# Transformer block: forgetting attention, gated spatial mixing, convolutional FFN, RMSNorm

A Trainium2 kernel in Tile, and a series of changes to it. Each change is traced through the code, then its result is given.

The kernel keeps almost every matmul operand as a high and a low F32R part and sums three or four products per pair, mostly in PSUM. It projects the normalised input in token-major blocks and in q/k blocks, runs the spatial gate, and then runs eight attention heads of four row-block pairs each, with the row minimum of the negated logits as the softmax shift. `sg_out` and the loop over `wo` add the two halves of the output projection to the residual `hT`, after which 22 feed-forward slices pass through `up` and `down`. Nearly all SBUF tiles come from the pool `big`, where the tags "G", "H", "A", "raw" and others are reused by successive phases. Tile orders the engines and DMAs by tracking accesses to tiles, and a tile waits for a slot of its tag until an earlier holder has been used for the last time.

## The reference

~~~python
import jax, jax.numpy as jnp
from jax import lax
import numpy as np
D_MODEL = 1024
BATCH = 1
SEQ = 1024
DEPTH = 1
MIX_WIDTH = D_MODEL
ATT_WIDTH = MIX_WIDTH // 2
GMLP_WIDTH = MIX_WIDTH - ATT_WIDTH
ATT_HEAD_DIM = 64
N_ATT_HEADS = ATT_WIDTH // ATT_HEAD_DIM
N_GMLP_GROUPS = 8
GMLP_GROUP_DIM = GMLP_WIDTH // N_GMLP_GROUPS
CHUNK = 128
Q_BLOCK = 128
D_FF = 2816
CONV_WIDTH = 3
EPS = 1e-6
Q_END = ATT_WIDTH
K_END = 2 * ATT_WIDTH
V_END = 3 * ATT_WIDTH
U_END = V_END + GMLP_WIDTH
G_END = U_END + GMLP_WIDTH
IN_COLS = G_END + N_ATT_HEADS
kernel_name = "fox_gmlp_convffn_hybrid"
def rmsnorm(x, gain):
    xf = x.astype(jnp.float32)
    y = xf * lax.rsqrt(jnp.mean(xf * xf, axis=-1, keepdims=True) + EPS)
    return y.astype(x.dtype) * gain
def forgetting_attention(q, k, v, log_f):
    B, S, H, Dh = q.shape
    nb = S // Q_BLOCK
    c = jnp.cumsum(log_f, axis=1)
    c_k = c.transpose(0, 2, 1)[:, :, None, :]
    key_pos = jnp.arange(S)
    qb = q.reshape(B, nb, Q_BLOCK, H, Dh).transpose(1, 0, 2, 3, 4)
    cb = c.reshape(B, nb, Q_BLOCK, H).transpose(1, 0, 3, 2)
    pb = key_pos.reshape(nb, Q_BLOCK)
    scale = Dh ** -0.5
    def block(args):
        qi, ci, pi = args
        logits = jnp.einsum('bqhd,bkhd->bhqk', qi, k).astype(jnp.float32) * scale
        logits = logits + ci[..., None] - c_k
        causal = pi[:, None] >= key_pos[None, :]
        logits = jnp.where(causal, logits, -jnp.inf)
        p = jax.nn.softmax(logits, axis=-1).astype(v.dtype)
        return jnp.einsum('bhqk,bkhd->bqhd', p, v)
    out = lax.map(block, (qb, cb, pb))
    return out.transpose(1, 0, 2, 3, 4).reshape(B, S, H * Dh)
def chunked_spatial_gating(u, vg, v_gain, w_s, b_s):
    B, S, G, Dg = u.shape
    nc = S // CHUNK
    vg = rmsnorm(vg, v_gain.reshape(G, Dg))
    vc = vg.reshape(B, nc, CHUNK, G, Dg)
    w = w_s * jnp.tril(jnp.ones((CHUNK, CHUNK), dtype=w_s.dtype))
    mixed = jnp.einsum('gij,bnjgd->bnigd', w, vc) + b_s.T[None, None, :, :, None]
    return (u * mixed.reshape(B, S, G, Dg)).reshape(B, S, G * Dg)
def conv_ffn(x, w_up, conv_w, conv_b, w_down):
    h = x @ w_up
    h = lax.conv_general_dilated(
        h, conv_w[:, None, :], window_strides=(1,),
        padding=[(CONV_WIDTH - 1, 0)],
        dimension_numbers=('NWC', 'WIO', 'NWC'),
        feature_group_count=h.shape[-1]) + conv_b
    a, g = jnp.split(h, 2, axis=-1)
    return (jax.nn.silu(g) * a) @ w_down
def setup_inputs(seed: int = 0) -> dict:
    key = jax.random.key(seed)
    ks = jax.random.split(key, 16)
    f32 = jnp.float32
    x = jax.random.normal(ks[0], (BATCH, SEQ, D_MODEL), f32)
    norm_mix_g = 1.0 + 0.02 * jax.random.normal(ks[1], (DEPTH, D_MODEL), f32)
    w_in = jax.random.normal(ks[2], (DEPTH, D_MODEL, IN_COLS), f32) * D_MODEL ** -0.5
    b_forget = 2.0 + 0.5 * jax.random.normal(ks[3], (DEPTH, N_ATT_HEADS), f32)
    gmlp_norm_g = 1.0 + 0.02 * jax.random.normal(ks[4], (DEPTH, GMLP_WIDTH), f32)
    w_spatial = jax.random.normal(ks[5], (DEPTH, N_GMLP_GROUPS, CHUNK, CHUNK), f32) * CHUNK ** -0.5
    b_spatial = 1.0 + 0.1 * jax.random.normal(ks[6], (DEPTH, N_GMLP_GROUPS, CHUNK), f32)
    w_out = jax.random.normal(ks[7], (DEPTH, MIX_WIDTH, D_MODEL), f32) * MIX_WIDTH ** -0.5
    norm_ffn_g = 1.0 + 0.02 * jax.random.normal(ks[8], (DEPTH, D_MODEL), f32)
    w_up = jax.random.normal(ks[9], (DEPTH, D_MODEL, 2 * D_FF), f32) * D_MODEL ** -0.5
    conv_w = jax.random.normal(ks[10], (DEPTH, CONV_WIDTH, 2 * D_FF), f32) * CONV_WIDTH ** -0.5
    conv_b = 0.01 * jax.random.normal(ks[11], (DEPTH, 2 * D_FF), f32)
    w_down = jax.random.normal(ks[12], (DEPTH, D_FF, D_MODEL), f32) * D_FF ** -0.5
    norm_final_g = 1.0 + 0.02 * jax.random.normal(ks[13], (D_MODEL,), f32)
    return {"x": x, "norm_mix_g": norm_mix_g, "w_in": w_in, "b_forget": b_forget,
            "gmlp_norm_g": gmlp_norm_g, "w_spatial": w_spatial, "b_spatial": b_spatial,
            "w_out": w_out, "norm_ffn_g": norm_ffn_g, "w_up": w_up, "conv_w": conv_w,
            "conv_b": conv_b, "w_down": w_down, "norm_final_g": norm_final_g}
def reference(x, norm_mix_g, w_in, b_forget, gmlp_norm_g, w_spatial, b_spatial,
              w_out, norm_ffn_g, w_up, conv_w, conv_b, w_down, norm_final_g):
    B, S, _ = x.shape
    h = x
    for layer in range(DEPTH):
        xn = rmsnorm(h, norm_mix_g[layer])
        proj = xn @ w_in[layer]
        q = proj[..., :Q_END].reshape(B, S, N_ATT_HEADS, ATT_HEAD_DIM)
        k = proj[..., Q_END:K_END].reshape(B, S, N_ATT_HEADS, ATT_HEAD_DIM)
        v = proj[..., K_END:V_END].reshape(B, S, N_ATT_HEADS, ATT_HEAD_DIM)
        log_f = jax.nn.log_sigmoid(
            (proj[..., G_END:] + b_forget[layer]).astype(jnp.float32))
        att = forgetting_attention(q, k, v, log_f)
        uv = jax.nn.gelu(proj[..., V_END:G_END])
        u = uv[..., :GMLP_WIDTH].reshape(B, S, N_GMLP_GROUPS, GMLP_GROUP_DIM)
        vg = uv[..., GMLP_WIDTH:].reshape(B, S, N_GMLP_GROUPS, GMLP_GROUP_DIM)
        sg = chunked_spatial_gating(u, vg, gmlp_norm_g[layer], w_spatial[layer], b_spatial[layer])
        mix = jnp.concatenate([att, sg], axis=-1)
        h = h + mix @ w_out[layer]
        h = h + conv_ffn(rmsnorm(h, norm_ffn_g[layer]), w_up[layer], conv_w[layer],
                         conv_b[layer], w_down[layer])
    return rmsnorm(h, norm_final_g)
_drawn_inputs = setup_inputs
def setup_inputs(seed=0):
    import zlib
    import numpy as np
    out = dict(_drawn_inputs(seed))
    spreads = {}
    factors = {'norm_mix_g': 3.543,
     'gmlp_norm_g': 8.0,
     'norm_ffn_g': 4.552,
     'conv_b': 22.153,
     'norm_final_g': 7.537}
    for name, (base, spread) in spreads.items():
        noise = np.random.default_rng([zlib.crc32(name.encode()), seed]).standard_normal(out[name].shape)
        drawn = base * np.exp(spread * noise) if base else spread * noise
        out[name] = __import__('jax').numpy.asarray(drawn.astype(out[name].dtype))
    for name, factor in factors.items():
        out[name] = (out[name] * factor).astype(out[name].dtype)
    return out
~~~

## The kernel

This version passes the check below.

~~~python
from contextlib import ExitStack
import concourse.bass as bass
import concourse.tile as tile
from concourse import mybir
from concourse.masks import make_identity
from concourse._compat import with_exitstack
F32 = mybir.dt.float32
F32R = mybir.dt.float32r
BF16 = mybir.dt.bfloat16
AF = mybir.ActivationFunctionType
ALU = mybir.AluOpType
AX = mybir.AxisListType
P = 128
EPS = 1e-6
BIG = 3.0e38
NFF = 22
C_G1, C_G2, C_GF, C_BS, C_CW = 0, 8, 16, 24, 32
C_CB = C_CW + 44 * 3
C_N = C_CB + 44
@with_exitstack
def block_kernel(ctx: ExitStack, tc: tile.TileContext, xT, xtok, wtm, wqk, wf, cpk, bfv,
                 ggain, wsp, wout, wup, wdn, outT):
    nc = tc.nc
    act, dve, pool, pe, sp = nc.scalar, nc.vector, nc.gpsimd, nc.tensor, nc.sync
    cst = ctx.enter_context(tc.tile_pool(name="cst", bufs=1))
    sml = ctx.enter_context(tc.tile_pool(name="sml", bufs=8))
    big = ctx.enter_context(tc.tile_pool(name="big", bufs=1))
    drm = ctx.enter_context(tc.tile_pool(name="drm", bufs=1, space=bass.MemoryType.DRAM))
    psd = ctx.enter_context(tc.tile_pool(name="psd", bufs=2, space=bass.MemoryType.PSUM))
    psb = ctx.enter_context(tc.tile_pool(name="psb", bufs=4, space=bass.MemoryType.PSUM))
    uid = [0]
    def nm(s):
        uid[0] += 1
        return f"{s}_{uid[0]}"
    BUFS = {"x1": 4, "x2": 4, "t3": 1, "t2": 1, "t01": 1, "pt": 3, "V": 4, "H": 4, "G": 4, "A": 2,
            "whl": 2, "raw": 3}
    def sb(tag, shape, dt=F32):
        return big.tile(shape, dt, tag=tag, bufs=BUFS[tag], name=nm(tag))
    def bank():
        return psb.tile([P, 512], F32, tag="b", name=nm("pb"))
    def dbl():
        return psd.tile([P, 1024], F32, tag="d", name=nm("pd"))
    def f32(ap):
        return ap.bitcast(F32)
    cp = cst.tile([P, C_N], F32, name="cp")
    sp.dma_start(out=cp, in_=cpk)
    g1 = cp[:, C_G1:C_G1 + 8]
    g2 = cp[:, C_G2:C_G2 + 8]
    gf = cp[:, C_GF:C_GF + 8]
    bs = cp[:, C_BS:C_BS + 8]
    eps = cst.tile([P, 1], F32, name="eps")
    one = cst.tile([P, 1], F32, name="one")
    lim = cst.tile([P, 1], F32, name="lim")
    dve.memset(eps, EPS)
    dve.memset(one, 1.0)
    dve.memset(lim, BIG)
    ident = cst.tile([P, P], F32, name="ident")
    make_identity(nc, ident)
    identb = cst.tile([P, P], BF16, name="identb")
    dve.tensor_copy(identb, ident)
    maskb = cst.tile([P, P], BF16, name="maskb")
    pool.memset(maskb, 0.0)
    pool.affine_select(out=maskb, in_=maskb, pattern=[[-1, P]], compare_op=ALU.is_ge,
                       fill=BIG, base=0, channel_multiplier=1)
    ones = cst.tile([P, P], F32R, name="ones")
    pool.memset(f32(ones), 1.0)
    bf_sb = cst.tile([8, 1], F32, name="bf_sb")
    rstd1 = cst.tile([P, 8], F32, name="rstd1")
    ss1 = cst.tile([P, 8], F32, name="ss1")
    ncq = cst.tile([P, 8, 8], F32, name="ncq")
    qd = drm.tile([8, 2, 64, 1024], F32, name="qd")
    kd = drm.tile([8, 2, 64, 1024], F32, name="kd")
    rbd = drm.tile([8, P], F32, name="rbd")
    ncd = drm.tile([8, 1024], F32, name="ncd")
    XTAG = [("x1", "x1"), ("x1", "x1"), ("x2", "x2"), ("x2", "x2"), ("t3",), ("t2",), ("t01", "pt"), ("pt", "pt")]
    def xtile(k):
        if len(XTAG[k]) == 1:
            t = sb(XTAG[k][0], [P, 2, 1024], F32R)
            return t[:, 0, :], t[:, 1, :]
        return tuple(sb(g, [P, 1024], F32R) for g in XTAG[k])
    X = [None] * 8
    def load_x(k):
        xr = sb("raw", [P, 1024])
        X[k] = xtile(k)
        parts = [(0, 512), (512, 1024)] if k == 0 else [(0, 1024)]
        for a, b in parts:
            sp.dma_start(out=xr[:, a:b], in_=xT[k * P:(k + 1) * P, a:b])
        for a, b in parts:
            act.activation(X[k][0][:, a:b], xr[:, a:b], AF.Copy, scale=g1[:, k:k + 1])
            dve.scalar_tensor_tensor(out=X[k][1][:, a:b], in0=xr[:, a:b], scalar=g1[:, k:k + 1],
                                     in1=f32(X[k][0][:, a:b]), op0=ALU.mult, op1=ALU.subtract)
    def split_w(src, hl, hi_eng="act", lo_eng="dve"):
        h, l = hl
        if hi_eng == "act":
            act.copy(h, src)
        elif hi_eng == "pool":
            pool.tensor_copy(h, src)
        else:
            dve.tensor_copy(h, src)
        eng = dve if lo_eng == "dve" else pool
        eng.tensor_tensor(out=l, in0=src, in1=f32(h), op=ALU.subtract)
    def tm_block(bi, first, evac):
        d0, d1 = dbl(), dbl()
        banks = [bank() for _ in range(4)] + [d0[:, 0:512], d0[:, 512:1024],
                                              d1[:, 0:512], d1[:, 512:1024]]
        for kk in range(4):
            if first:
                load_x(2 * kk)
            wr = sb("raw", [P, 2, 512])
            whl = sb("whl", [P, 2, 2, 512], F32R)
            if first and kk == 0:
                for j in range(2):
                    sp.dma_start(out=wr[:, j, :], in_=wtm[bi, kk, :, j, :])
                    split_w(wr[:, j, :], (whl[:, 0, j, :], whl[:, 1, j, :]))
            else:
                sp.dma_start(out=wr, in_=wtm[bi, kk])
                split_w(wr, (whl[:, 0], whl[:, 1]))
            if first:
                load_x(2 * kk + 1)
            for j in range(2):
                k = 2 * kk + j
                for tt in range(8):
                    xs = slice(tt * P, (tt + 1) * P)
                    pe.matmul(banks[tt], X[k][0][:, xs], whl[:, 0, j, :], start=(k == 0), stop=False)
                    pe.matmul(banks[tt], X[k][0][:, xs], whl[:, 1, j, :], start=False, stop=False)
                    pe.matmul(banks[tt], X[k][1][:, xs], whl[:, 0, j, :], start=False, stop=(k == 7))
        for tt in range(8):
            evac(tt, banks[tt])
    def rstd_pass():
        for c in range(4):
            xa = sb("A", [P, 2, 1024])
            sp.dma_start(out=xa, in_=xtok[2 * c * P:(2 * c + 2) * P, :].rearrange("(j p) d -> p j d", p=P))
            for j in range(2):
                tt = 2 * c + j
                act.activation(xa[:, j, :], xa[:, j, :], AF.Square, accum_out=ss1[:, tt:tt + 1])
        act.activation(rstd1, ss1, AF.Sqrt, bias=eps[:, 0:1], scale=1.0 / 1024)
        dve.reciprocal(rstd1, rstd1)
    vgt = []
    def evac_vg(tt, ps):
        if tt % 4 == 0:
            vgt.append(sb("G", [P, 4, 512]))
        act.activation(vgt[tt // 4][:, tt % 4, :], ps, AF.Gelu_apprx_tanh, scale=rstd1[:, tt:tt + 1])
    ut = []
    def evac_u(tt, ps):
        if tt % 4 == 0:
            ut.append(sb("A", [P, 4, 512]))
        act.activation(ut[tt // 4][:, tt % 4, :], ps, AF.Gelu_apprx_tanh, scale=rstd1[:, tt:tt + 1])
    V = []
    def evac_v(tt, ps):
        if tt % 2 == 0:
            V.append(sb("V", [P, 2, 8, 2, 64], F32R))
        v = V[tt // 2]
        p3 = ps.rearrange("p (h d) -> p h d", h=8)
        act.activation(v[:, tt % 2, :, 0, :], p3, AF.Copy, scale=rstd1[:, tt:tt + 1])
        dve.scalar_tensor_tensor(out=v[:, tt % 2, :, 1, :], in0=p3, scalar=rstd1[:, tt:tt + 1],
                                 in1=f32(v[:, tt % 2, :, 0, :]), op0=ALU.mult, op1=ALU.subtract)
    pend = []
    tm_block(0, True, lambda tt, ps: pend.append((tt, ps)))
    rstd_pass()
    for tt, ps in pend:
        evac_vg(tt, ps)
    vgs = [None] * 4
    def gate_norm():
        gms = cst.tile([P, 64], F32, name="gms")
        gg = sb("raw", [P, 512])
        sp.dma_start(out=gg, in_=ggain.to_broadcast((P, 512)))
        for hf in range(2):
            sq = sb("G", [P, 4, 512])
            pool.tensor_tensor(out=sq, in0=vgt[hf], in1=vgt[hf], op=ALU.mult)
            dve.tensor_reduce(out=gms[:, hf * 32:(hf + 1) * 32],
                              in_=sq.rearrange("p t (g d) -> p (t g) d", d=64), axis=AX.X, op=ALU.add)
        act.activation(gms, gms, AF.Sqrt, bias=eps[:, 0:1], scale=1.0 / 64)
        dve.reciprocal(gms, gms)
        for c in range(4):
            vgs[c] = sb("H", [P, 2, 2, 8, 64], F32R)
        for hf in range(2):
            v3 = vgt[hf].rearrange("p t (g d) -> p (t g) d", d=64)
            dve.tensor_tensor(out=v3, in0=v3,
                              in1=gms[:, hf * 32:(hf + 1) * 32].unsqueeze(2).to_broadcast((P, 32, 64)),
                              op=ALU.mult)
            pool.tensor_tensor(out=vgt[hf], in0=vgt[hf], in1=gg.unsqueeze(1).to_broadcast((P, 4, 512)),
                               op=ALU.mult)
            for c in range(4):
                src = vgt[hf][:, :, c * P:(c + 1) * P].rearrange("p t (g d) -> p g t d", g=2)
                h = vgs[c][:, 0, :, hf * 4:hf * 4 + 4, :]
                l = vgs[c][:, 1, :, hf * 4:hf * 4 + 4, :]
                act.copy(h, src)
                dve.tensor_tensor(out=l, in0=src, in1=f32(h), op=ALU.subtract)
    gate_norm()
    tm_block(1, False, evac_u)
    rb = sb("G", [P, 1024])
    pst = bank()
    pe.transpose(pst[0:8, 0:P], rstd1, ident)
    rbt = sb("raw", [8, P])
    dve.tensor_copy(rbt, pst[0:8, 0:P])
    sp.dma_start(out=rbd, in_=rbt)
    sp.dma_start(out=rb, in_=rbd.rearrange("a b -> (a b)").unsqueeze(0).to_broadcast((P, 1024)))
    tm_block(2, False, evac_v)
    def forget():
        wf_sb = sb("raw", [P, 8, 8])
        sp.dma_start(out=wf_sb, in_=wf)
        sp.dma_start(out=bf_sb, in_=bfv)
        wf_hl = sb("raw", [P, 8, 64], F32R)
        pool.memset(f32(wf_hl), 0.0)
        dve.tensor_copy(wf_hl[:, :, 0:8], wf_sb)
        dve.tensor_tensor(out=wf_hl[:, :, 32:40], in0=wf_sb, in1=f32(wf_hl[:, :, 0:8]), op=ALU.subtract)
        z = sb("raw", [8, 1024])
        e = sb("raw", [8, 1024])
        for hf in range(2):
            ts_ = slice(hf * 512, hf * 512 + 512)
            ps = bank()
            for k in range(8):
                for s in range(2):
                    pe.matmul(ps[0:64, :], wf_hl[:, k, :], X[k][s][:, ts_], start=(k == 0 and s == 0),
                              stop=(k == 7 and s == 1))
            act.copy(z[:, ts_], ps[32:40, :])
            dve.tensor_tensor(out=z[:, ts_], in0=ps[0:8, :], in1=z[:, ts_], op=ALU.add)
        dve.tensor_tensor(out=z, in0=z, in1=rb[0:8, :], op=ALU.mult)
        dve.tensor_scalar(out=z, in0=z, scalar1=bf_sb[:, 0:1], scalar2=None, op0=ALU.add)
        dve.scalar_tensor_tensor(out=e, in0=z, scalar=-1.0, in1=z, op0=ALU.mult, op1=ALU.max)
        act.activation(e, e, AF.Exp, scale=-1.0)
        act.activation(e, e, AF.Ln, bias=one[0:8, 0:1])
        dve.tensor_scalar(out=z, in0=z, scalar1=-1.0, scalar2=0.0, op0=ALU.mult, op1=ALU.max)
        dve.tensor_tensor(out=z, in0=z, in1=e, op=ALU.add)
        dve.tensor_tensor_scan(out=e, data0=z, data1=z, initial=0.0, op0=ALU.add, op1=ALU.bypass)
        sp.dma_start(out=ncd, in_=e)
        ps = bank()
        for tt in range(8):
            pe.transpose(ps[:, tt * 8:(tt + 1) * 8], e[:, tt * P:(tt + 1) * P], ident[0:8, 0:8])
        dve.tensor_copy(ncq, ps[:, 0:64])
    forget()
    sgT = [None] * 4
    def spatial():
        wr = sb("raw", [P, 8, P])
        sp.dma_start(out=wr, in_=wsp)
        pool.affine_select(out=wr, in_=wr, pattern=[[0, 8], [1, P]], compare_op=ALU.is_ge,
                           fill=0.0, base=0, channel_multiplier=-1)
        ws = sb("whl", [P, 2, 8, P], F32R)
        split_w(wr, (ws[:, 0], ws[:, 1]))
        for g in range(8):
            c, j = g // 2, g % 2
            ps = bank()
            pe.matmul(ps, ws[:, 0, g, :], vgs[c][:, 0, j], start=True, stop=False)
            pe.matmul(ps, ws[:, 0, g, :], vgs[c][:, 1, j], start=False, stop=False)
            pe.matmul(ps, ws[:, 1, g, :], vgs[c][:, 0, j], start=False, stop=True)
            for hf in range(2):
                u3 = ut[hf][:, :, g * 64:(g + 1) * 64]
                dve.scalar_tensor_tensor(out=u3, in0=ps[:, hf * 256:(hf + 1) * 256].rearrange("p (t d) -> p t d", d=64),
                                         scalar=bs[:, g:g + 1], in1=u3, op0=ALU.add, op1=ALU.mult)
        for c in range(4):
            sgT[c] = sb("G", [P, 2, 1024], F32R)
            for hf in range(2):
                ps = bank()
                for t in range(4):
                    pe.transpose(ps[:, t * P:(t + 1) * P], ut[hf][:, t, c * P:(c + 1) * P], ident)
                o = slice(hf * 512, hf * 512 + 512)
                act.copy(sgT[c][:, 0, o], ps)
                dve.tensor_tensor(out=sgT[c][:, 1, o], in0=ps, in1=f32(sgT[c][:, 0, o]), op=ALU.subtract)
    def qk_proj(p):
        for w in range(2):
            wr = sb("raw", [P, 1024])
            sp.dma_start(out=wr, in_=wqk[2 * p + w])
            whl = sb("whl", [P, 2, 1024], F32R)
            split_w(wr, (whl[:, 0], whl[:, 1]))
            ps = dbl()
            for k in range(8):
                ks = slice(k * P, (k + 1) * P)
                for wi, xi in ((0, 0), (0, 1), (1, 0)):
                    for hf in range(2):
                        o = slice(hf * 512, hf * 512 + 512)
                        pe.matmul(ps[:, o], whl[:, wi, ks], X[k][xi][:, o], start=(k == 0 and wi == 0 and xi == 0),
                                  stop=(k == 7 and wi == 1))
            st = sb("H", [P, 2, 1024])
            dve.scalar_tensor_tensor(out=st[:, 1, :], in0=ps, scalar=(-0.125 if w == 0 else 1.0), in1=rb,
                                     op0=ALU.mult, op1=ALU.mult)
            act.copy(st[:, 0, :].bitcast(F32R), st[:, 1, :])
            pool.tensor_tensor(out=st[:, 1, :], in0=st[:, 1, :], in1=st[:, 0, :], op=ALU.subtract)
            dst = qd if w == 0 else kd
            for j in range(2):
                sp.dma_start(out=dst[2 * p + j].rearrange("s d t -> d s t"), in_=st[j * 64:(j + 1) * 64])
    qk_proj(0)
    spatial()
    for p in range(1, 4):
        qk_proj(p)
    attT = [None] * 4
    hT = [None] * 4
    TTAG = ["t01", "t01", "t2", "t3"]
    def att_head(h, order=(0, 1, 2, 3)):
        p, hh = h // 2, h % 2
        A, B = sb("x1", [P, 1024], F32R), sb("x1", [P, 1024], F32R)
        nck, B2 = sb("x2", [P, 1024]), sb("x2", [P, 1024], F32R)
        sp.dma_start(out=f32(A), in_=qd[h].rearrange("s d t -> (s d) t"))
        sp.dma_start(out=f32(B), in_=kd[h].rearrange("s d t -> (s d) t"))
        sp.dma_start(out=nck, in_=ncd[h:h + 1, :].to_broadcast((P, 1024)))
        sp.dma_start(out=f32(B2[0:64, :]), in_=kd[h, 1])
        sp.dma_start(out=f32(B2[64:128, :]), in_=kd[h, 0])
        if hh == 0:
            attT[p] = sb("A" if p < 2 else "G", [P, 2, 1024], F32R)
        po = None
        for i in order:
            w1, w2 = (2 * i + 1) * P, (2 * i + 2) * P
            tp = sb(TTAG[i], [P, w1 + w2])
            tj = (tp[:, 0:w1], tp[:, w1:w1 + w2])
            if i < 2:
                pd = dbl()
                pss = (pd[:, 0:512], pd[:, 512:1024])
            for jj in range(2):
                j = 2 * i + jj
                n = (j + 1) * P
                ps = pss[jj] if i < 2 else dbl()
                qs = slice(j * P, (j + 1) * P)
                t = tj[jj]
                pool.tensor_scalar(out=t, in0=nck[:, 0:n], scalar1=-1.0, scalar2=ncq[:, j, h:h + 1],
                                   op0=ALU.mult, op1=ALU.add)
                for c in range(0, n, 512):
                    e = min(n, c + 512)
                    last = e == n
                    pe.matmul(ps[:, c:e], A[:, qs], B[:, c:e], start=True, stop=False)
                    pe.matmul(ps[:, c:e], A[:, qs], B2[:, c:e], start=False, stop=not last)
                    if last:
                        pe.matmul(ps[:, n - P:n], identb, maskb, start=False, stop=True)
                mn = sml.tile([P, 1], F32, tag="mn", name=nm("mn"))
                rs = sml.tile([P, 1], F32, tag="rs", name=nm("rs"))
                dve.tensor_tensor_reduce(out=t, in0=ps[:, 0:n], in1=t, scale=1.0, scalar=lim[:, 0:1],
                                         op0=ALU.add, op1=ALU.min, accum_out=mn)
                act.activation(t, t, AF.Exp, bias=mn[:, 0:1], scale=-1.0, accum_out=rs)
                dve.reciprocal(rs, rs)
                pool.tensor_scalar(out=t, in0=t, scalar1=rs[:, 0:1], scalar2=1.0, op0=ALU.mult, op1=ALU.mult)
            if i % 2 == 0:
                po = bank()
            oc = (i % 2) * 256
            for k0 in range(0, 2 * i + 2, 2):
                pt = sb("pt", [P, 2, 512], F32R)
                ptr = bank()
                diag = k0 == 2 * i
                blocks = [(k0, 0, 0), (k0, 1, 128)] + ([(k0 + 1, 1, 256)] if diag else
                                                      [(k0 + 1, 0, 256), (k0 + 1, 1, 384)])
                w = 384 if diag else 512
                for k, jj, c in blocks:
                    pe.transpose(ptr[:, c:c + P], tj[jj][:, k * P:(k + 1) * P], ident)
                act.copy(pt[:, 0, 0:w], ptr[:, 0:w])
                dve.tensor_tensor(out=pt[:, 1, 0:w], in0=ptr[:, 0:w], in1=f32(pt[:, 0, 0:w]), op=ALU.subtract)
                for k in (k0, k0 + 1):
                    lhs = V[k // 2][:, k % 2, h, :, :].rearrange("p s d -> p (s d)")
                    half = k == 2 * i + 1
                    o = (k - k0) * 256
                    n = 128 if half else 256
                    oo = oc + (128 if half else 0)
                    for s in range(2):
                        pe.matmul(po[:, oo:oo + n], lhs, pt[:, s, o:o + n], start=(k == 0 and s == 0),
                                  stop=(s == 1 and half))
            if i % 2 == 1:
                hf = i // 2
                o = slice(hf * 512, hf * 512 + 512)
                r = slice(hh * 64, hh * 64 + 64)
                tm = sb("raw", [P, 512])
                act.copy(tm[r], po[64:128, :])
                dve.tensor_tensor(out=tm[r], in0=po[0:64, :], in1=tm[r], op=ALU.add)
                act.copy(attT[p][r, 0, o], tm[r])
                pool.tensor_tensor(out=attT[p][r, 1, o], in0=tm[r], in1=f32(attT[p][r, 0, o]), op=ALU.subtract)
    def sg_out(dp):
        wr = sb("raw", [P, 2, 512])
        sp.dma_start(out=wr, in_=wout[1, dp])
        whl = sb("whl", [P, 2, 2, 512], F32R)
        split_w(wr, (whl[:, 0], whl[:, 1]), "act", "pool")
        hT[dp] = sb("H", [P, 2, 1024])
        sp.dma_start(out=hT[dp], in_=xT[2 * dp * P:(2 * dp + 2) * P, :].rearrange("(j p) t -> p j t", p=P))
        for j in range(2):
            for hf in range(2):
                o = slice(hf * 512, hf * 512 + 512)
                ps = bank()
                for k in range(4):
                    ks = slice(k * P, (k + 1) * P)
                    pe.matmul(ps, whl[:, 0, j, ks], sgT[k][:, 0, o], start=(k == 0), stop=False)
                    pe.matmul(ps, whl[:, 0, j, ks], sgT[k][:, 1, o], start=False, stop=False)
                    pe.matmul(ps, whl[:, 1, j, ks], sgT[k][:, 0, o], start=False, stop=(k == 3))
                dve.tensor_tensor(out=hT[dp][:, j, o], in0=ps, in1=hT[dp][:, j, o], op=ALU.add)
    FILL = {}
    for h in range(8):
        att_head(h)
        if h == 3:
            for c in range(4):
                sg_out(c)
    xn = [None] * 8
    wo = []
    for dp in range(4):
        wr = sb("raw", [P, 2, 512])
        sp.dma_start(out=wr, in_=wout[0, dp])
        whl = sb("whl" if dp < 2 else "V", [P, 2, 2, 512], F32R)
        split_w(wr, (whl[:, 0], whl[:, 1]), "act", "pool")
        wo.append(whl)
    def row_rstd(acc, hl, rrow, n):
        act.copy(hl[0], acc)
        dve.tensor_tensor(out=hl[1], in0=acc, in1=f32(hl[0]), op=ALU.subtract)
        ps = bank()
        pe.matmul(ps[:, 0:n], ones, hl[0], start=True, stop=False)
        pe.matmul(ps[:, 0:n], ones, hl[1], start=False, stop=True)
        act.activation(rrow, ps[:, 0:n], AF.Sqrt, bias=eps[:, 0:1], scale=1.0 / 1024)
        dve.reciprocal(rrow, rrow)
    nt = sb("G", [P, 4, 512])
    nt2 = sb("G", [P, 4, 512], F32R)
    for hf in range(2):
        o = slice(hf * 512, hf * 512 + 512)
        acc = nt[:, hf, :]
        for D in range(8):
            dp, j = D // 2, D % 2
            ps = bank()
            for k in range(4):
                ks = slice(k * P, (k + 1) * P)
                pe.matmul(ps, wo[dp][:, 0, j, ks], attT[k][:, 0, o], start=(k == 0), stop=False)
                pe.matmul(ps, wo[dp][:, 0, j, ks], attT[k][:, 1, o], start=False, stop=False)
                pe.matmul(ps, wo[dp][:, 1, j, ks], attT[k][:, 0, o], start=False, stop=(k == 3))
            hv = hT[dp][:, j, o]
            dve.tensor_tensor(out=hv, in0=ps, in1=hv, op=ALU.add)
            if D == 0:
                act.activation(acc, hv, AF.Square)
            else:
                act.activation(nt[:, 2, :], hv, AF.Square)
                dve.tensor_tensor(out=acc, in0=acc, in1=nt[:, 2, :], op=ALU.add)
        rrow = nt[:, hf, :]
        row_rstd(acc, (nt2[:, 2 * hf, :], nt2[:, 2 * hf + 1, :]), rrow, 512)
        for D in range(8):
            if hf == 0:
                xn[D] = xtile(D)
            hv = hT[D // 2][:, D % 2, o]
            tmp = sb("raw", [P, 512])
            dve.scalar_tensor_tensor(out=tmp, in0=hv, scalar=g2[:, D:D + 1], in1=rrow, op0=ALU.mult, op1=ALU.mult)
            act.copy(xn[D][0][:, o], tmp)
            eng = dve if D % 2 else pool
            eng.tensor_tensor(out=xn[D][1][:, o], in0=tmp, in1=f32(xn[D][0][:, o]), op=ALU.subtract)
    acts = [None] * NFF
    wds = [None] * NFF
    def up(i):
        ca = sb("A", [P, 2, 1024])
        whls = []
        for s in range(2):
            wr = sb("raw", [P, 1024])
            sp.dma_start(out=wr, in_=wup[i, s])
            whl = sb("V", [P, 2, 1024], F32R)
            split_w(wr, (whl[:, 0], whl[:, 1]), "act", "pool")
            whls.append(whl)
        pss = [dbl(), dbl()]
        def mm(s, k, hf):
            ks = slice(k * P, (k + 1) * P)
            o = slice(hf * 512, hf * 512 + 512)
            for wi, xi in ((0, 0), (0, 1), (1, 0)):
                pe.matmul(pss[s][:, o], whls[s][:, wi, ks], xn[k][xi][:, o], start=(k == 0 and wi == 0 and xi == 0),
                          stop=(k == 7 and wi == 1))
        def conv(s):
            ps = pss[s]
            ch = s * NFF + i
            c = ca[:, s, :]
            w = [cp[:, C_CW + ch * 3 + t:C_CW + ch * 3 + t + 1] for t in range(3)]
            act.activation(c, ps, AF.Identity, bias=cp[:, C_CB + ch:C_CB + ch + 1], scale=w[2])
            dve.scalar_tensor_tensor(out=c[:, 1:1024], in0=ps[:, 0:1023], scalar=w[1], in1=c[:, 1:1024],
                                     op0=ALU.mult, op1=ALU.add)
            dve.scalar_tensor_tensor(out=c[:, 2:1024], in0=ps[:, 0:1022], scalar=w[0], in1=c[:, 2:1024],
                                     op0=ALU.mult, op1=ALU.add)
        if i == 0:
            for hf in range(2):
                for s in range(2):
                    for k in range(8):
                        mm(s, k, hf)
            conv(0)
            conv(1)
        else:
            for s in range(2):
                for k in range(8):
                    for hf in range(2):
                        mm(s, k, hf)
                conv(s)
        act.activation(ca[:, 1, :], ca[:, 1, :], AF.Silu)
        dve.tensor_tensor(out=ca[:, 0, :], in0=ca[:, 0, :], in1=ca[:, 1, :], op=ALU.mult)
        a = sb("G", [P, 2, 1024], F32R)
        acts[i] = a
        split_w(ca[:, 0, :], (a[:, 0, :], a[:, 1, :]))
        wr = sb("raw", [P, 1024])
        sp.dma_start(out=wr, in_=wdn[i * P:(i + 1) * P, :])
        whl = sb("whl", [P, 2, 1024], F32R)
        split_w(wr, (whl[:, 0], whl[:, 1]), "act", "pool")
        wds[i] = whl
    def down(i0, hfs=(0, 1), after=None):
        ffs = (i0, i0 + 1)
        order = [(D, hf) for D in range(8) for hf in hfs]
        for D, hf in order:
            o = slice(hf * 512, hf * 512 + 512)
            ds_ = slice(D * P, (D + 1) * P)
            ps = bank()
            n = 0
            for f in ffs:
                for wi, xi in ((0, 0), (0, 1), (1, 0)):
                    pe.matmul(ps, wds[f][:, wi, ds_], acts[f][:, xi, o], start=(n == 0), stop=(n == 5))
                    n += 1
            hv = hT[D // 2][:, D % 2, o]
            dve.tensor_tensor(out=hv, in0=ps, in1=hv, op=ALU.add)
            if after is not None:
                after(D, hf, hv)
    up(0)
    up(1)
    for g in range(NFF // 2):
        if g + 1 < NFF // 2:
            up(2 * g + 2)
        if g < NFF // 2 - 1:
            down(2 * g)
            up(2 * g + 3)
    nt = sb("V", [P, 4, 512])
    nt2 = sb("V", [P, 4, 512], F32R)
    for hf in range(2):
        o = slice(hf * 512, hf * 512 + 512)
        acc = nt[:, hf, :]
        def after(D, hf, hv):
            if D == 0:
                act.activation(acc, hv, AF.Square)
            else:
                act.activation(nt[:, 2, :], hv, AF.Square)
                dve.tensor_tensor(out=acc, in0=acc, in1=nt[:, 2, :], op=ALU.add)
        down(NFF - 2, (hf,), after)
        row_rstd(acc, (nt2[:, 2 * hf, :], nt2[:, 2 * hf + 1, :]), acc, 512)
        for D in range(8):
            hv = hT[D // 2][:, D % 2, o]
            dve.scalar_tensor_tensor(out=hv, in0=hv, scalar=gf[:, D:D + 1], in1=acc, op0=ALU.mult, op1=ALU.mult)
            sp.dma_start(out=outT[D * P:(D + 1) * P, o], in_=hv)
def layouts(inp):
    import numpy as np
    g = {n: np.asarray(a) for n, a in inp.items()}
    x = g["x"][0]
    w_in = g["w_in"][0]
    kp = w_in.reshape(8, P, 2568)
    tm = np.stack([kp[:, :, 2048:2560], kp[:, :, 1536:2048], kp[:, :, 1024:1536]])
    tm = tm.reshape(3, 4, 2, P, 512).transpose(0, 1, 3, 2, 4)
    qk = np.stack([kp[:, :, (b % 2) * 512 + (b // 2) * P:(b % 2) * 512 + (b // 2 + 1) * P] for b in range(8)])
    qk = qk.transpose(0, 2, 1, 3).reshape(8, P, 1024)
    wf = kp[:, :, 2560:2568].transpose(1, 0, 2)
    cw = g["conv_w"][0].reshape(3, 44, P).transpose(2, 1, 0).reshape(P, 132)
    cb = g["conv_b"][0].reshape(44, P).T
    col = lambda v: v.reshape(8, P).T
    cpk = np.concatenate([col(g["norm_mix_g"][0]), col(g["norm_ffn_g"][0]), col(g["norm_final_g"]),
                          g["b_spatial"][0].T, cw, cb], axis=1)
    wo = g["w_out"][0].reshape(2, 4, P, 4, 2, P).transpose(0, 3, 2, 4, 1, 5).reshape(2, 4, P, 2, 512)
    wu = g["w_up"][0].reshape(8, P, 2, NFF, P).transpose(3, 2, 1, 0, 4).reshape(NFF, 2, P, 1024)
    r = {"xT": x.T, "xtok": x, "wtm": tm, "wqk": qk, "wf": wf, "cpk": cpk,
         "bfv": g["b_forget"][0].reshape(8, 1), "ggain": g["gmlp_norm_g"][0].reshape(1, 512),
         "wsp": g["w_spatial"][0].transpose(2, 0, 1), "wout": wo, "wup": wu, "wdn": g["w_down"][0]}
    return {n: np.ascontiguousarray(a) for n, a in r.items()}
def kernel(**inputs):
    import numpy as np
    import concourse.bacc as bacc
    from concourse.bass_utils import run_bass_kernel_spmd
    arrays = layouts(inputs)
    nc = bacc.Bacc("TRN2", target_bir_lowering=False, num_devices=1)
    args = {n: nc.dram_tensor(n, a.shape, mybir.dt.from_np(a.dtype), kind="ExternalInput").ap()
            for n, a in arrays.items()}
    args["outT"] = nc.dram_tensor("outT", (1024, 1024), F32, kind="ExternalOutput").ap()
    with tile.TileContext(nc) as tc:
        block_kernel(tc, **args)
    r = run_bass_kernel_spmd(nc, [arrays], core_ids=[0])
    return np.ascontiguousarray(r.results[0]["outT"].T)[None]
~~~

## The check

Each version is built for the chip and then run in the instruction-level simulator with its race detector on. The run must end, and the outputs must be finite and agree with the reference within bounds. A version can fail by a data race (a PSUM bank conflict among them), a semaphore race, a deadlock, NaN or inf, wrong values, a read of memory that it has not written, or a refusal by the build. The simulator fills memory that was never written with NaN and refuses most reads of bytes that still belong to an earlier tile. Tile gives a tile its slot at its first write; tiles of one tag take their slots in the order in which the code first writes them, while other ready work may be reordered; a deadlock over slots is found when the kernel is built.

## Change 1, to the kernel above

~~~diff
--- before.py
+++ after.py
@@ -283,6 +283,7 @@
     for p in range(1, 4):
         qk_proj(p)
     attT = [None] * 4
+    attF = [None] * 4
     hT = [None] * 4
     TTAG = ["t01", "t01", "t2", "t3"]
     def att_head(h, order=(0, 1, 2, 3)):
@@ -378,9 +379,8 @@
     FILL = {}
     for h in range(8):
         att_head(h)
-        if h == 3:
-            for c in range(4):
-                sg_out(c)
+    for c in range(4):
+        sg_out(c)
     xn = [None] * 8
     wo = []
     for dp in range(4):
~~~

The change moves the four sg_out calls from after the fourth head to after all eight att_head calls, and adds an unused list attF. Two things are to be checked: whether attT[2] and attT[3] can get slots of tag "G" while sgT still awaits its readers in sg_out, and whether the "raw" tiles of sg_out can be written without waiting on the tm tiles of later heads.

`spatial` leaves `sgT[0]` to `sgT[3]` in tag "G", which has four slots. Their last readers are the matmuls of `sg_out`, and each of the four calls reads all four tiles, so no slot frees before `sg_out(3)`. `attT[2]` also has tag "G". Its first write is `act.copy(attT[p][r, 0, o], tm[r])` in head 4 at `i == 1`, so that copy waits for `sg_out`.

Tag "raw" has three slots, and heads 4 to 7 write eight `tm` tiles before `wr` of `sg_out(0)`. A `tm` is released only after the copy into `attT[p]` and the subtract behind it. The two `tm` tiles of head 4 and the first of head 5 all feed `attT[2]`, so they fill the three slots and stay. The second `tm` of head 5 finds none, its `po` keeps a bank, and `wr` stands later in the same tag.

The circle closes: `attT[2]` waits for `sg_out`, `sg_out` waits for a "raw" slot, and that slot waits for the copy into `attT[2]`.

Verdict: it deadlocks.

Result: the version deadlocked.

~~~text
DeadlockException: Deadlock detected!
Tile G_370_2519 (needed by I-2602, InstTensorCopy from kernel.py::360) is waiting for a slot of tag 'G' of pool 'big' (bufs=4); all of that tag's slots are held by G_112_1148, G_115_1163, G_118_1178, G_121_1193.
Tile raw_474_2976 (needed by I-2977, InstTensorCopy from kernel.py::358) is waiting for a slot of tag 'raw' of pool 'big' (bufs=3); all of that tag's slots are held by raw_390_2599, raw_420_2741, raw_444_2834.
Tile pb_550_3283 (needed by I-3284, InstMatmult from kernel.py::341) is waiting for a slot of tag 'b' of pool 'psb' (bufs=4); all of that tag's slots are held by pb_452_2866, pb_486_3013, pb_507_3102, pb_540_3248.
If the tiles on a line above must be live at the same time, raise bufs= for their tag or give some of them another tag.
  line 554, in kernel: with tile.TileContext(nc) as tc:
~~~

## Change 2, to the kernel above

~~~diff
--- before.py
+++ after.py
@@ -23,7 +23,7 @@
     nc = tc.nc
     act, dve, pool, pe, sp = nc.scalar, nc.vector, nc.gpsimd, nc.tensor, nc.sync
     cst = ctx.enter_context(tc.tile_pool(name="cst", bufs=1))
-    sml = ctx.enter_context(tc.tile_pool(name="sml", bufs=8))
+    sml = ctx.enter_context(tc.tile_pool(name="sml", bufs=4))
     big = ctx.enter_context(tc.tile_pool(name="big", bufs=1))
     drm = ctx.enter_context(tc.tile_pool(name="drm", bufs=1, space=bass.MemoryType.DRAM))
     psd = ctx.enter_context(tc.tile_pool(name="psd", bufs=2, space=bass.MemoryType.PSUM))
@@ -72,6 +72,8 @@
     kd = drm.tile([8, 2, 64, 1024], F32, name="kd")
     rbd = drm.tile([8, P], F32, name="rbd")
     ncd = drm.tile([8, 1024], F32, name="ncd")
+    hpd = drm.tile([4, P, 2, 1024], F32, name="hpd")
+    rsd = drm.tile([8, 8, P], F32, name="rsd")
     XTAG = [("x1", "x1"), ("x1", "x1"), ("x2", "x2"), ("x2", "x2"), ("t3",), ("t2",), ("t01", "pt"), ("pt", "pt")]
     def xtile(k):
         if len(XTAG[k]) == 1:
@@ -363,8 +365,8 @@
         sp.dma_start(out=wr, in_=wout[1, dp])
         whl = sb("whl", [P, 2, 2, 512], F32R)
         split_w(wr, (whl[:, 0], whl[:, 1]), "act", "pool")
-        hT[dp] = sb("H", [P, 2, 1024])
-        sp.dma_start(out=hT[dp], in_=xT[2 * dp * P:(2 * dp + 2) * P, :].rearrange("(j p) t -> p j t", p=P))
+        hs = sb("H", [P, 2, 1024])
+        sp.dma_start(out=hs, in_=xT[2 * dp * P:(2 * dp + 2) * P, :].rearrange("(j p) t -> p j t", p=P))
         for j in range(2):
             for hf in range(2):
                 o = slice(hf * 512, hf * 512 + 512)
@@ -374,7 +376,8 @@
                     pe.matmul(ps, whl[:, 0, j, ks], sgT[k][:, 0, o], start=(k == 0), stop=False)
                     pe.matmul(ps, whl[:, 0, j, ks], sgT[k][:, 1, o], start=False, stop=False)
                     pe.matmul(ps, whl[:, 1, j, ks], sgT[k][:, 0, o], start=False, stop=(k == 3))
-                dve.tensor_tensor(out=hT[dp][:, j, o], in0=ps, in1=hT[dp][:, j, o], op=ALU.add)
+                dve.tensor_tensor(out=hs[:, j, o], in0=ps, in1=hs[:, j, o], op=ALU.add)
+        sp.dma_start(out=hpd[dp], in_=hs)
     FILL = {}
     for h in range(8):
         att_head(h)
@@ -389,6 +392,9 @@
         whl = sb("whl" if dp < 2 else "V", [P, 2, 2, 512], F32R)
         split_w(wr, (whl[:, 0], whl[:, 1]), "act", "pool")
         wo.append(whl)
+    for dp in range(4):
+        hT[dp] = sb("H", [P, 2, 1024])
+        sp.dma_start(out=hT[dp], in_=hpd[dp])
     def row_rstd(acc, hl, rrow, n):
         act.copy(hl[0], acc)
         dve.tensor_tensor(out=hl[1], in0=acc, in1=f32(hl[0]), op=ALU.subtract)
~~~

The change stores each sg_out result from a temporary hs into the DRAM tile hpd, reloads it into hT after the heads, halves the buffers of sml, and declares rsd. Two things are to be checked: whether each load of hT[dp] from hpd[dp] follows the complete store of hs, and whether four slots each suffice for the mn and rs tiles in flight.

Each `sg_out(dp)` adds into `hs` four times, over two `j` and two `hf`, and then `sp.dma_start(out=hpd[dp], in_=hs)` reads the whole tile. The load into `hT[dp]` names the same 128 × 2 × 1024 range of a tracked tile, so Tile makes it wait for the store's semaphore. The Trainium skill's page "DMA: Bandwidth & Descriptors" says that the full count of 16 means all data has landed. In tag "H" the four `hs` precede the four `hT`, and their stores wait for no `hT`.

Tags `mn` and `rs` each see 64 tiles, one per head and `j`. An `mn` is released by the Exp that takes it as bias, an `rs` by the `pool.tensor_scalar` that scales `t`. The fifth `mn` waits for the first Exp, and the fifth Exp waits, for its `rs`, on the first scaling. Both waits point to work written earlier on a `t` that already exists, so four slots delay and never close a circle. `rsd` is never accessed.

Verdict: it passes the check.

Result: the version passed the check.

## Change 3, on top of change 2

~~~diff
--- before.py
+++ after.py
@@ -32,7 +32,7 @@
     def nm(s):
         uid[0] += 1
         return f"{s}_{uid[0]}"
-    BUFS = {"x1": 4, "x2": 4, "t3": 1, "t2": 1, "t01": 1, "pt": 3, "V": 4, "H": 4, "G": 4, "A": 2,
+    BUFS = {"at": 3, "x1": 4, "x2": 4, "t3": 1, "t2": 1, "t01": 1, "pt": 3, "V": 4, "H": 4, "G": 4, "A": 2,
             "whl": 2, "raw": 3}
     def sb(tag, shape, dt=F32):
         return big.tile(shape, dt, tag=tag, bufs=BUFS[tag], name=nm(tag))
@@ -285,6 +285,7 @@
     for p in range(1, 4):
         qk_proj(p)
     attT = [None] * 4
+    attF = [None] * 4
     hT = [None] * 4
     TTAG = ["t01", "t01", "t2", "t3"]
     def att_head(h, order=(0, 1, 2, 3)):
@@ -297,7 +298,8 @@
         sp.dma_start(out=f32(B2[0:64, :]), in_=kd[h, 1])
         sp.dma_start(out=f32(B2[64:128, :]), in_=kd[h, 0])
         if hh == 0:
-            attT[p] = sb("A" if p < 2 else "G", [P, 2, 1024], F32R)
+            attF[p] = sb("H", [P, 2, 1024])
+        rs = sml.tile([P, 8], F32, tag="rs", name=nm("rs"))
         po = None
         for i in order:
             w1, w2 = (2 * i + 1) * P, (2 * i + 2) * P
@@ -322,12 +324,9 @@
                     if last:
                         pe.matmul(ps[:, n - P:n], identb, maskb, start=False, stop=True)
                 mn = sml.tile([P, 1], F32, tag="mn", name=nm("mn"))
-                rs = sml.tile([P, 1], F32, tag="rs", name=nm("rs"))
                 dve.tensor_tensor_reduce(out=t, in0=ps[:, 0:n], in1=t, scale=1.0, scalar=lim[:, 0:1],
                                          op0=ALU.add, op1=ALU.min, accum_out=mn)
-                act.activation(t, t, AF.Exp, bias=mn[:, 0:1], scale=-1.0, accum_out=rs)
-                dve.reciprocal(rs, rs)
-                pool.tensor_scalar(out=t, in0=t, scalar1=rs[:, 0:1], scalar2=1.0, op0=ALU.mult, op1=ALU.mult)
+                act.activation(t, t, AF.Exp, bias=mn[:, 0:1], scale=-1.0, accum_out=rs[:, j:j + 1])
             if i % 2 == 0:
                 po = bank()
             oc = (i % 2) * 256
@@ -355,11 +354,21 @@
                 hf = i // 2
                 o = slice(hf * 512, hf * 512 + 512)
                 r = slice(hh * 64, hh * 64 + 64)
-                tm = sb("raw", [P, 512])
-                act.copy(tm[r], po[64:128, :])
-                dve.tensor_tensor(out=tm[r], in0=po[0:64, :], in1=tm[r], op=ALU.add)
-                act.copy(attT[p][r, 0, o], tm[r])
-                pool.tensor_tensor(out=attT[p][r, 1, o], in0=tm[r], in1=f32(attT[p][r, 0, o]), op=ALU.subtract)
+                act.copy(attF[p][r, 0, o], po[64:128, :])
+                dve.tensor_tensor(out=attF[p][r, 0, o], in0=po[0:64, :], in1=attF[p][r, 0, o], op=ALU.add)
+        ptr = bank()
+        rt = sb("raw", [8, P])
+        pe.transpose(ptr[0:8, 0:P], rs, ident)
+        dve.reciprocal(rt, ptr[0:8, 0:P])
+        sp.dma_start(out=rsd[h], in_=rt)
+        sp.dma_start(out=attF[p][hh * 64:hh * 64 + 64, 1, :],
+                     in_=rsd[h].rearrange("a b -> (a b)").unsqueeze(0).to_broadcast((64, 1024)))
+        if hh == 1:
+            attT[p] = sb("A" if p < 2 else "G", [P, 2, 1024], F32R)
+            f = attF[p]
+            pool.tensor_tensor(out=f[:, 0, :], in0=f[:, 0, :], in1=f[:, 1, :], op=ALU.mult)
+            act.copy(attT[p][:, 0, :], f[:, 0, :])
+            pool.tensor_tensor(out=attT[p][:, 1, :], in0=f[:, 0, :], in1=f32(attT[p][:, 0, :]), op=ALU.subtract)
     def sg_out(dp):
         wr = sb("raw", [P, 2, 512])
         sp.dma_start(out=wr, in_=wout[1, dp])
~~~

The change applies the softmax reciprocal after the value product, gathering row sums in rs, passing reciprocals through rsd, and building attT from a new "H" tile attF once per head pair. Two things are to be checked: whether attF, hs and hT can take and release the four "H" slots in written order, and whether rsd[h] supplies all eight columns' reciprocals in attF's token order.

Tag "H" has four slots, and after `qk_proj` its first writes run `attF[0]`, `attF[1]`, four `hs`, `attF[2]`, `attF[3]`, four `hT`. An `attF[p]` is released once the odd head has built `attT[p]`. For `p < 2` that tile takes an "A" slot, which `ut` frees in `spatial`. For the other two it takes a "G" slot, freed when `sg_out(3)` has read `sgT`. The `hs` tiles come before `attF[2]` and leave through their stores to `hpd`. Every release needs only work written earlier, so the slots rotate.

The Exp writes column `j` of `rs`, with `j` from 0 to 7, and the transpose puts the sum of token 128·j + q at row `j`, column q. Flattening `rsd[h]` by "a b -> (a b)" keeps that index, and the load waits for the store. In `attF` the column is 512·(i//2) + 256·(i%2) + 128·jj + q, which is also 128·j + q. Two loads fill all 128 rows of plane 1 before the multiply, and scaling after a linear product changes the result only by rounding.

Verdict: it passes the check.

Result: the version passed the check.

## Change 4, on top of change 3

~~~diff
--- before.py
+++ after.py
@@ -390,9 +390,8 @@
     FILL = {}
     for h in range(8):
         att_head(h)
-        if h == 3:
-            for c in range(4):
-                sg_out(c)
+    for c in range(4):
+        sg_out(c)
     xn = [None] * 8
     wo = []
     for dp in range(4):
~~~

The change moves the four sg_out calls from after the fourth head to after all eight att_head calls. Two things are to be checked: whether sg_out can finish reading sgT without depending on attT[2] or attT[3], which take "G" slots earlier in the code, and whether the four hs tiles can get "H" slots while attF[2] and attF[3] may still hold theirs.

`sgT[0]` to `sgT[3]` fill the four "G" slots until the last `sg_out` call, so `act.copy(attT[p][:, 0, :], f[:, 0, :])` of heads 5 and 7 waits. Other ready work may be reordered, so instructions written behind that copy need not wait with it. In tag "raw" the tiles ahead of `wr` are the `rt` of the heads. Each `rt` is released by its store to `rsd[h]`, which does not touch `attT`. Each `po` is read into `attF` by a copy and an add, so its bank frees as well. `sg_out` thus gets its "raw" slots and banks, and reads `sgT`, with no step through `attT[2]` or `attT[3]`.

In tag "H", `attF[0]` and `attF[1]` leave through `attT[0]` and `attT[1]`, which lie in "A". `attF[2]` and `attF[3]` hold two of the four slots. The first two `hs` take the other two; the third follows the store to `hpd[0]`, the fourth the store to `hpd[1]`. After `sg_out(3)` the "G" slots free, both `attT` tiles are written, both `attF` tiles are released, and the four `hT` follow. No wait leads back.

Verdict: it passes the check.

Result: the version passed the check.

## Change 5, on top of change 3

~~~diff
--- before.py
+++ after.py
@@ -357,7 +357,7 @@
                 act.copy(attF[p][r, 0, o], po[64:128, :])
                 dve.tensor_tensor(out=attF[p][r, 0, o], in0=po[0:64, :], in1=attF[p][r, 0, o], op=ALU.add)
         ptr = bank()
-        rt = sb("raw", [8, P])
+        rt = sml.tile([8, P], F32, tag="rt", name=nm("rt"), bufs=2)
         pe.transpose(ptr[0:8, 0:P], rs, ident)
         dve.reciprocal(rt, ptr[0:8, 0:P])
         sp.dma_start(out=rsd[h], in_=rt)
~~~

The change moves the reciprocal tile rt in att_head from the shared tag "raw" in big to its own tag "rt" with two buffers in sml. Two things are to be checked: whether the two added [8, P] slots fit in the SBUF space that the cst, sml and big pools leave, and whether an rt slot is reused only after its store to rsd has finished.

`rt` is [8, P] F32, which is 512 bytes in the free dimension, and a tile of eight partitions still reserves those bytes on all 128. Two buffers add 1,024 bytes to `sml`, beside 128 for four `mn` and 128 for four `rs`: 1,280 in all. The tiles of `cst` sum to 3,072. In `big`, sixteen slots of "V", "H", "G", "A" and "whl" and the slots of "t3" and "t2" are 8 KiB each; "x1", "x2", "pt", "raw" and "t01" make fifteen of 4 KiB. That is 208,896 bytes. "raw" keeps three 4 KiB slots for its [P, 1024] tiles, so moving `rt` out frees nothing there.

The Trainium skill's page "SBUF — State Buffer" gives 224 KiB per partition less 16 KiB for descriptors, or 212,992 bytes. After `big`, at most 4,096 remain, and `cst` and `sml` ask for 4,352.

On reuse, the third `rt` would wait until the first store to `rsd` had read its slot, so that place holds. The build does not get that far, because `big` no longer fits behind the two smaller pools.

Verdict: the build refuses it.

Result: the version was refused by the build.

~~~text
ValueError: Not enough space for pool "big" with 204 kb per partition, max_allocated=0 in MemoryType.SB. There was 203.59375 kb per partition left
  Pool allocated at kernel.py:27
  line 570, in kernel: block_kernel(tc, **args)
~~~
